# A change to a kernel

A Trainium2 kernel in Tile. Each change is traced through the code before it is run; then its result is given, and at the end why.

## The inputs

From the reference program:

~~~python
D_MODEL = 1024
BATCH = 1
SEQ = 256
DEPTH = 1
GRID_W = 64
CTX_LEN = 256
MLA_HEADS = 8
MLA_NOPE = 64
MLA_ROPE = 32
MLA_QK = MLA_NOPE + MLA_ROPE
MLA_V = 64
Q_LORA = 384
KV_LORA = 256
NA_HEADS = 8
NA_DIM = 64
NA_WIN_H = 8
NA_WIN_W = 16
MIX_WIDTH = MLA_HEADS * MLA_V + NA_HEADS * NA_DIM
Q_COLS = Q_LORA + NA_HEADS * NA_DIM
KV_COLS = KV_LORA + MLA_ROPE + 2 * NA_HEADS * NA_DIM
N_GROUPS = 4
EXPERTS_PER_GROUP = 4
N_EXPERTS = N_GROUPS * EXPERTS_PER_GROUP
TOP_K_IN_GROUP = 2
D_EXPERT = 512
Q_BLOCK = 128
ROPE_THETA = 10000.0
NORM_EPS = 1e-6
MASK_VALUE = -1e30
CHUNK = 64
D_MIX = D_MODEL
HEAD_DIM = 64
N_HEADS_A = 8
N_HEADS_B = 8
D_A = N_HEADS_A * HEAD_DIM
D_B = N_HEADS_B * HEAD_DIM
SG_BLOCK = 128
D_FF = 2816
CONV_W = 3
EPS = 1e-6
D_IN = 2 * D_A + 3 * D_B + N_HEADS_B
_drawn_inputs = setup_inputs
def setup_inputs(seed=0):
    out = dict(first_inputs(seed))
    for name, value in second_inputs(seed + 1).items():
        if name != "x":
            out[name + "_2"] = value
    return out
def setup_inputs(seed=0):
    import zlib
    import numpy as np
    out = dict(_drawn_inputs(seed))
    spreads = {}
    factors = {'b_mod': 2.728,
     'norm_attn_g': 8.0,
     'norm_ffn_g': 4.956,
     'q_a_norm_g': 8.0,
     'kv_a_norm_g': 8.0,
     'na_rel_bias': 4.467,
     'b_router_group': 8.0,
     'b_router_expert': 8.0,
     'norm_mix_g_2': 3.508,
     'sg_ln_g_2': 7.938,
     'norm_ffn_g_2': 11.191,
     'b_conv_2': 22.955,
     'norm_final_g_2': 21.554,
     'sg_b_2': 3.254}
    for name, (base, spread) in spreads.items():
        noise = np.random.default_rng([zlib.crc32(name.encode()), seed]).standard_normal(out[name].shape)
        drawn = base * np.exp(spread * noise) if base else spread * noise
        out[name] = __import__('jax').numpy.asarray(drawn.astype(out[name].dtype))
    for name, factor in factors.items():
        out[name] = (out[name] * factor).astype(out[name].dtype)
    return out
~~~

## The kernel

This version passes the check below. Parts that the changes do not touch are left out, as marked.

~~~python
import math
from contextlib import ExitStack
import numpy as np
import concourse.bass as bass
import concourse.tile as tile
from concourse import mybir
F32 = mybir.dt.float32
F32R = mybir.dt.float32r
I32 = mybir.dt.int32
AF = mybir.ActivationFunctionType
OP = mybir.AluOpType
AX = mybir.AxisListType
PSUM = bass.MemoryType.PSUM
P = 128
D = 1024
KD = 8
T = 256
# ... lines 18 to 23 left out
BW = 127
class Cols:
    def __init__(self):
        self.at, self.parts, self.n = {}, [], 0
# ... lines 28 to 32 left out
        self.at[name] = (self.n, self.n + a.shape[1])
# ... lines 34 to 37 left out
def _consts():
    c = Cols()
    f = np.float32
    c.add("ident", np.eye(P, dtype=f))
# ... lines 42 to 51 left out
    c.add("win", np.where(ok, 0.0, NEG).astype(f))
# ... lines 53 to 69 left out
    g = 2048 // (k * P)
    return a.reshape(m // g, g, P, k * P).transpose(0, 2, 1, 3).reshape(m // g, P, 2048)
def _kmaj(w):
    k, n = w.shape[0] // P, w.shape[1]
    g = 2048 // n
    return w.reshape(k // g, g, P, n).transpose(0, 2, 1, 3).reshape(k // g, P, 2048)
# ... lines 76 to 81 stand in the diff
def layout(i):
    g = {k: np.asarray(v) for k, v in i.items()}
    out = {}
    out["consts"] = _consts().array()
    v = Cols()
    cc = np.stack([g["c"][0], g["c_ctx"]], axis=-1)
    v.add("cond", cc.reshape(KD, P, 2).transpose(1, 0, 2))
    v.add("b_mod", _col(g["b_mod"][0]))
    for n in ("norm_attn_g", "norm_ffn_g", "q_a_norm_g", "kv_a_norm_g", "norm_mix_g_2", "norm_ffn_g_2"):
# ... lines 91 to 110 left out
    uq = g["w_uq"][0].reshape(3, P, 768).transpose(1, 0, 2).reshape(P, 2304)
# ... lines 112 to 126 left out
    out["relb"] = np.tile(rb.reshape(1, -1), (64, 1))
# ... lines 128 to 150 left out
def build(tc, xT, cT, consts, vec, wmod, wA, relb, wE, wC, sgw, sgb, sgln, gfin, out, dbg=None):
# ... lines 152 to 154 left out
    mm = nc.tensor.matmul
    dbg = dbg or {}
    def dump(name, ap):
        if name in dbg:
            nc.sync.dma_start(dbg[name], ap)
    with ExitStack() as top:
        def pool(st, name, bufs=1, side="left", **kw):
            return st.enter_context(tc.tile_pool(name=name, bufs=bufs, side=side, reuse_waits="tile", **kw))
        cp = pool(top, "cp")
        wp = pool(top, "wp", bufs=WPB)
# ... lines 165 to 170 stand in the diff
        C = cp.tile([P, consts.shape[1]], F32, name="C")
        nc.gpsimd.dma_start(V, vec)
        nc.gpsimd.dma_start(C, consts)
        ones = cp.tile([P, P], F32, name="ones")
        nc.vector.memset(ones, 1.0)
        eps = cp.tile([P, 1], F32, name="eps")
        nc.vector.memset(eps, EPS)
        def vv(name):
            a, b = vat[name]
            return V[:, a:b]
        def cst(name, rows=P):
            a, b = cat[name]
            return C[:rows, a:b]
        ident = cst("ident")
        cnt = [0]
        def nm_(base):
            cnt[0] += 1
            return f"{base}{cnt[0]}"
        def bank():
            return psp.tile([P, 512], F32, name=nm_("b"), tag="b")
# ... lines 191 to 193 left out
        def queue(d):
            if last[0] is not None:
                tc.add_manual_dep(d.ins, last[0].ins.name, order_only, reason="loads in order")
            last[0] = d
            return d
        def load(src, n=2048, pl=None):
            t = (pl or rawp).tile([P, 2048], F32, name=nm_("raw"), tag="raw")
            queue(nc.sync.dma_start(t[:, :n], src[:, :n]))
            return t
        splitpools = [wp]
        turn = [0]
        def split(src, n=2048, pl=None):
            raw = load(src, n, pl)
            out = []
            for a in range(0, n, 1024):
                b = min(a + 1024, n)
                pl = splitpools[turn[0] % len(splitpools)]
                turn[0] += 1
                h = pl.tile([P, 1024], F32R, name=nm_("wh"), tag="wh")
                l = pl.tile([P, 1024], F32R, name=nm_("wl"), tag="wl")
                nc.scalar.copy(h[:, : b - a], raw[:, a:b])
                nc.vector.tensor_sub(l[:, : b - a], raw[:, a:b], h[:, : b - a])
                out.append((h, l))
            return out
        def pairhl(name):
            return (ho.tile([P, KD, T], F32R, name=name + "H", tag="tH"), ho.tile([P, KD, T], F32R, name=name + "L", tag="tL"))
        def mm3(ps, a, b, start, stop):
            (ah, al), (bh, bl) = a, b
            mm(ps, ah, bh, start=start, stop=False)
            mm(ps, ah, bl, start=False, stop=False)
            mm(ps, al, bh, start=False, stop=stop)
# ... lines 225 to 227 left out
        def square_sum(acc_, m, src, pl, tag):
            if m == 0:
                nc.scalar.activation(acc_, src, AF.Square)
            else:
                sq = pl.tile([P, acc_.shape[-1]], F32, name=nm_("sq"), tag=tag)
                nc.scalar.activation(sq, src, AF.Square)
                nc.vector.tensor_add(acc_, acc_, sq)
        def rstd_cols(sums, n, col):
            nb = sums.shape[-1] // P
            pc = bank()
            for b in range(nb):
                mm(pc[:, b:b + 1], sums[:, b * P:(b + 1) * P], ones[:, 0:1], start=True, stop=True)
            nc.scalar.activation(col, pc[:, :nb], AF.Sqrt, bias=eps, scale=1.0 / n)
            nc.vector.reciprocal(col, col)
        def spread(col):
            nb = col.shape[-1]
            pb = bank()
            for b in range(nb):
                mm(pb[:, b * P:(b + 1) * P], col[:, b:b + 1].to_broadcast([P, P]), ident, start=True, stop=True)
            return pb
        sr = ExitStack()
        with ExitStack() as sa:
            ap = pool(sa, "ap")
            big = pool(sr, "big", bufs=BIG, side="right")
            def bigt(shape, name, dt=F32):
                n = int(np.prod(shape[1:]))
                t = big.tile([P, 2048], dt, name=name, tag="raw")
                t = t[:shape[0], :n]
                if len(shape) == 3:
                    return t.rearrange("p (a b) -> p a b", a=shape[1])
                if len(shape) == 4:
                    return t.rearrange("p (a b c) -> p a b c", a=shape[1], b=shape[2])
                return t
            mod = ap.tile([P, 16, 2], F32, name="mod")
            mod2 = cp.tile([P, 32], F32, name="mod2")
            sil = ap.tile([P, KD, 2], F32, name="sil")
            nc.scalar.activation(sil, vv("cond").rearrange("p (k r) -> p k r", r=2), AF.Silu)
            acc = ap.tile([P, 2048], F32, name="acc")
            kvHL = pairhl("kv")
            kvH, kvL = [w.rearrange("p k t -> p (k t)")[:, :1024].rearrange("p (m n) -> p m n", m=2) for w in kvHL]
            qH, qL = [w.rearrange("p k t -> p (k t)")[:, 1024:1792].rearrange("p (m n) -> p m n", m=3) for w in kvHL]
            def modcols(rows, dst, r):
                pt = bank()
                for i in range(4):
                    nc.tensor.transpose(pt[:, i * P:(i + 1) * P], rows[:, i * P:(i + 1) * P], ident)
                src = pt.rearrange("p (i j w) -> p j i w", i=4, w=32)[:, :, :, 0:r]
                nc.vector.tensor_copy(dst.rearrange("p (j i) r -> p j i r", i=4), src)
            def mod_step(i):
                raw = load(wmod[8 + i])
                sc = sil[:, i % 8, 0:1]
                if i % 8 == 0:
# ... lines 279 to 296 stand in the diff
                CX = load(cT.rearrange("p k t -> p (k t)")).rearrange("p (k t) -> p k t", k=KD)
                sums = pp.tile([P, 512], F32, name="sumsA")
                for k in range(KD):
                    square_sum(sums[:, :T], k, X[:, k], pr, "sq")
                    square_sum(sums[:, T:], k, CX[:, k], pr, "sq")
                col = pp.tile([P, 4], F32, name="colA")
                rstd_cols(sums, D, col)
                pb = spread(col)
                xn = [bigt([P, 4, 512], f"xn{i}") for i in range(2)]
                for k in range(KD):
                    d = xn[k // 4][:, k % 4]
                    nc.vector.tensor_mul(d[:, :T], X[:, k], pb[:, :T])
                    nc.vector.tensor_mul(d[:, T:], CX[:, k], pb[:, T:])
                pm = bank()
                for k in range(KD):
                    raw = load(wmod[k])
                    for j in range(4):
                        mm(pm[32 * j:32 * j + 2], sil[:, k, :], raw[:, j * 512:(j + 1) * 512], start=k == 0, stop=k == KD - 1)
                rows = ap.tile([P, 512], F32, name="rows", tag="rows")
                nc.vector.memset(rows, 0.0)
                for j in range(4):
                    nc.vector.tensor_copy(rows[32 * j:32 * j + 2], pm[32 * j:32 * j + 2])
                modcols(rows, mod, 2)
                nc.vector.tensor_add(mod, mod, vv("b_mod")[:, 0:16].unsqueeze(2).to_broadcast([P, 16, 2]))
                G = pp.tile([P, KD, 2], F32, name="G")
                nc.vector.scalar_tensor_tensor(G, mod[:, 8:16], 1.0, vv("norm_attn_g").unsqueeze(2).to_broadcast([P, KD, 2]),
                                               op0=OP.add, op1=OP.mult)
                hHt = [bigt([P, 4, 512], f"hH{i}", F32R) for i in range(2)]
                hLt = [bigt([P, 4, 512], f"hL{i}", F32R) for i in range(2)]
                hH = [hHt[k // 4][:, k % 4] for k in range(KD)]
                hL = [hLt[k // 4][:, k % 4] for k in range(KD)]
                for k in range(KD):
                    d = xn[k // 4][:, k % 4]
                    nc.vector.tensor_scalar(d[:, :T], d[:, :T], G[:, k, 0:1], mod[:, k, 0:1], op0=OP.mult, op1=OP.add)
                    nc.gpsimd.tensor_scalar(d[:, T:], d[:, T:], G[:, k, 1:2], mod[:, k, 1:2], op0=OP.mult, op1=OP.add)
                    nc.scalar.copy(hH[k], d)
                    nc.vector.tensor_sub(hL[k], d, hH[k])
                def proj(hl, o, n, width=P):
                    ps = bank()
                    h, l = hl
                    for k in range(KD):
# ... lines 338 to 369 stand in the diff
                nc.vector.tensor_mul(kr[0:32, 0:T], ps[0:32, 0:T], rt[0:32])
                nc.vector.tensor_mul(t1, ps[32:64, 0:T], rt[32:64])
                nc.vector.tensor_add(kr[0:32, 0:T], kr[0:32, 0:T], t1)
                nc.vector.tensor_copy(kr[0:32, T:], ps[0:32, T:])
                for h in range(8):
                    nc.gpsimd.tensor_copy(KM[h // 4][64:96, h % 4], kr[0:32])
                nc.gpsimd.memset(NQ, 0.0)
                pv = [bank() for _ in range(4)]
                for c in range(4):
# ... lines 379 to 384 stand in the diff
                        s = slice(kk * 512, (kk + 1) * 512)
                        for b in range(4):
                            tb = slice(b * P, (b + 1) * P)
                            mm3(pv[b], (hH[k][:, tb], hL[k][:, tb]), (h[:, s], l[:, s]), k == 0, k == KD - 1)
                for b in range(4):
                    nc.scalar.copy(NV[:, b], pv[b])
                for c in range(2):
                    for j, hl in enumerate(split(wA[5 + c])):
                        ps = proj(hl, 0, T)
                        for hh in range(2):
                            rw = slice(64 * hh, 64 * hh + 64)
                            nc.scalar.activation(NQ[rw, 2 * c + j, hh], ps[rw, :T], AF.Copy, scale=0.125)
                    mod_step(2 + 2 * c)
                    for j, hl in enumerate(split(wA[3 + c])):
                        ps = proj(hl, 0, 512)
                        nc.scalar.copy(NK[:, 2 * c + j], ps)
                    mod_step(3 + 2 * c)
            ar = pool(sa, "ar", bufs=2)
# ... lines 403 to 454 stand in the diff
                    mm3(ps, (h, l), (kvH[:, k], kvL[:, k]), k == 0, k == 1)
# ... lines 456 to 503 stand in the diff
            ready = []
            def moe_next():
                i = moe_q[0]
                moe_q[0] += 1
                if i % (NBIG + RAW) >= NBIG:
                    return load(moe_chunk(i))
                t = big.tile([P, 2048], F32, name=nm_("raw"), tag="raw")
                d = queue(nc.sync.dma_start(t, moe_chunk(i)))
                n = i - (NBIG + RAW)
# ... lines 513 to 544 stand in the diff
            col = bp.tile([P, 2], F32, name="colB")
            rstd_cols(sums, D, col)
            rstd = spread(col)
            G2 = bp.tile([P, KD], F32, name="G2")
            nc.vector.scalar_tensor_tensor(G2, mod2[:, 16:24], 1.0, vv("norm_ffn_g"), op0=OP.add, op1=OP.mult)
            H2 = bigt([P, KD, T], "H2")
            lg = bank()
            wr = vv("w_router").rearrange("p (k n) -> p k n", n=20)
            for k in range(KD):
                nc.vector.scalar_tensor_tensor(H2[:, k], X[:, k], G2[:, k:k + 1], rstd[:, :T], op0=OP.mult, op1=OP.mult)
                nc.scalar.activation(H2[:, k], H2[:, k], AF.Identity, bias=mod2[:, 8 + k:9 + k])
                mm(lg[:20, :T], wr[:, k], H2[:, k], start=k == 0, stop=k == KD - 1)
            lgs = bp.tile([20, T], F32, name="lgs")
            nc.vector.tensor_scalar(lgs, lg[:20, :T], vv("b_router")[0:20], None, op0=OP.add)
            lt = bank()
            for b in range(2):
                nc.tensor.transpose(lt[:, b * 20:(b + 1) * 20], lgs[:, b * P:(b + 1) * P], ident[:20, :20])
            L3 = bp.tile([P, 2, 20], F32, name="L3")
            nc.vector.tensor_copy(L3, lt[:, :40].rearrange("p (b n) -> p b n", b=2))
            hTH, hTL = [w.rearrange("p k t -> p (k t)").rearrange("p (b d) -> p b d", b=2) for w in pairhl("hT")]
            for b in range(2):
                for g in range(2):
                    tk = bank()
                    for k in range(4):
                        nc.tensor.transpose(tk[:, k * P:(k + 1) * P], H2[:, 4 * g + k, b * P:(b + 1) * P], ident)
                    o = slice(g * 512, (g + 1) * 512)
                    nc.scalar.copy(hTH[:, b, o], tk)
# ... lines 572 to 574 left out
            def bc(ap_, n):
                return ap_.unsqueeze(len(ap_.shape)).to_broadcast(list(ap_.shape) + [n])
            prio = cst("prio").unsqueeze(1).to_broadcast([P, 2, 4])
# ... lines 578 to 604 left out
            m2 = small([2], "m2")
# ... lines 606 to 619 left out
            nc.vector.tensor_mul(comb, gb, pe.unsqueeze(2).to_broadcast([P, 2, 4, 4]))
            nc.vector.tensor_mul(sel, gb, oh.unsqueeze(2).to_broadcast([P, 2, 4, 4]))
# ... lines 622 to 624 left out
            mm(rk[:, 0:16], cst("before"), sel[:, 0], start=True, stop=True)
            mm(rk[:, 16:32], ones, sel[:, 0], start=True, stop=False)
            mm(rk[:, 16:32], cst("before"), sel[:, 1], start=False, stop=True)
            mm(rk[:, 32:48], ones, sel[:, 0], start=True, stop=False)
            mm(rk[:, 32:48], ones, sel[:, 1], start=False, stop=True)
# ... lines 630 to 632 left out
            nc.vector.tensor_reduce(most, rk[:, 32:48], axis=AX.X, op=OP.max)
# ... lines 634 to 636 left out
            nc.vector.scalar_tensor_tensor(place, sel, -1000.0, rank, op0=OP.mult, op1=OP.add)
            S = bigt([P, 2, NE * CAP], "S", F32R).rearrange("p b (e s) -> p b e s", s=CAP)
            slot = cst("slot")
            for q in range(4):
                for b in range(2):
                    nc.vector.tensor_tensor(S[:, b, 4 * q:4 * q + 4], bc(place[:, b, 4 * q:4 * q + 4], CAP),
                                            slot.unsqueeze(1).to_broadcast([P, 4, CAP]), op=OP.is_equal)
            dump("comb", comb)
            dump("S", S.bitcast(F32))
            over = small([2, 16], "over")
            nc.vector.tensor_scalar(over, rank, float(CAP), None, op0=OP.is_ge)
            nc.vector.tensor_mul(over, over, comb)
            ovT = bp.tile([16, T], F32, name="ovT")
            ot = bank()
            for b in range(2):
                nc.tensor.transpose(ot[:16, b * P:(b + 1) * P], over[:, b], ident)
# ... lines 653 to 658 stand in the diff
                    r.append(ready.pop(0) if ready else moe_next())
                return r
            xe = None
            for p in range(8):
                if p % 2 == 0:
                    xe = bigt([P, KD, T], f"xe{p}")
                    for k in range(KD):
# ... lines 666 to 668 left out
                        for b in range(2):
                            rhs = S[:, b, 2 * p:2 * p + 4].rearrange("p e s -> p (e s)")
                            mm(o, hTH[:, b, k * P:(k + 1) * P], rhs, start=b == 0, stop=False)
                            mm(o, hTL[:, b, k * P:(k + 1) * P], rhs, start=False, stop=b == 1)
                        if k % 2 == 1:
                            nc.scalar.copy(xe[:, k - 1:k + 1], ps.rearrange("p (k t) -> p k t", k=2))
                o0 = (p % 2) * P
                aux = bank()
                for b in range(2):
                    Sp = S[:, b, 2 * p:2 * p + 2].rearrange("p e s -> p (e s)").bitcast(F32)
                    nc.tensor.transpose(aux[:, b * P:(b + 1) * P], Sp, ident)
                for b in range(2):
                    Sp = S[:, b, 2 * p:2 * p + 2].rearrange("p e s -> p (e s)").bitcast(F32)
                    mm(aux[:, 256:272], Sp, comb[:, b], start=b == 0, stop=b == 1)
                ST = br.tile([P, T], F32R, name=f"ST{p}", tag="ST")
                nc.vector.tensor_copy(ST, aux[:, :T])
# ... lines 685 to 687 left out
                def pairmm(ps, c0):
                    for hf in range(2):
                        wa, wb = next_pair()
                        for kk in range(4):
                            k = 4 * hf + kk
                            s = slice(kk * 512, (kk + 1) * 512)
                            la = mm(ps[0:64], xe[:, k, o0:o0 + 64], wa[:, s], start=k == 0, stop=k == KD - 1)
                            lb = mm(ps[64:128], xe[:, k, o0 + 64:o0 + 128], wb[:, s], start=k == 0, stop=k == KD - 1)
                        used.extend((la, lb))
                pg = bank()
# ... lines 698 to 703 stand in the diff
                pt = bank()
                for f in range(4):
                    nc.tensor.transpose(pt[:, f * P:(f + 1) * P], sg[:, f * P:(f + 1) * P], ident)
                hd = br.tile([P, 4, P], F32, name=f"hd{p}", tag="hd")
                nc.scalar.copy(hd, pt.rearrange("p (f t) -> p f t", f=4))
                pd = [bank(), bank()]
                for hf in range(2):
                    wa, wb = next_pair()
                    for ff in range(2):
                        f = 2 * hf + ff
                        for n in range(2):
                            s = slice(ff * D + n * 512, ff * D + (n + 1) * 512)
                            la = mm(pd[n][0:64], hd[:, f, 0:64], wa[:, s], start=f == 0, stop=f == 3)
                            lb = mm(pd[n][64:128], hd[:, f, 64:128], wb[:, s], start=f == 0, stop=f == 3)
                    used.extend((la, lb))
                yH = wp.tile([P, D], F32R, name=f"yH{p}", tag="wh")
                yL = wp.tile([P, D], F32R, name=f"yL{p}", tag="wl")
                for n in range(2):
# ... lines 722 to 737 stand in the diff
            with tc.If(n_most > CAP):
                with tc.For_i(0, NE, 1) as e:
                    cr = br.tile([P, T], F32, name="cr", tag="cr", bufs=1)
                    nc.gpsimd.dma_start(cr, ovD[bass.ds(e, 1)].to_broadcast([P, T]))
                    def dload(c):
                        t = rawp.tile([P, 2048], F32, name=f"fw{c}", tag="raw")
                        nc.sync.dma_start(t, wE[bass.ds(e, 1), c].rearrange("o p n -> p (o n)"))
                        return t
                    hid = br.tile([P, 4, T], F32, name="hid", tag="hid", bufs=1)
                    wg = [dload(0), dload(1)]
                    for f in range(4):
                        pg = bank()
                        for k in range(KD):
                            s = slice((k % 4) * 512 + f * P, (k % 4) * 512 + (f + 1) * P)
                            mm(pg[:, :T], wg[k // 4][:, s], H2[:, k], start=k == 0, stop=k == KD - 1)
                        nc.scalar.activation(hid[:, f], pg[:, :T], AF.Silu)
                    wu = [dload(2), dload(3)]
                    for f in range(4):
                        pu = bank()
                        for k in range(KD):
                            s = slice((k % 4) * 512 + f * P, (k % 4) * 512 + (f + 1) * P)
                            mm(pu[:, :T], wu[k // 4][:, s], H2[:, k], start=k == 0, stop=k == KD - 1)
# ... lines 760 to 762 left out
                    for m in range(KD):
                        ps = bank()
                        for f in range(4):
                            s = slice((f % 2) * D + m * P, (f % 2) * D + (m + 1) * P)
                            mm(ps[:, :T], wd[f // 2][:, s], hid[:, f], start=f == 0, stop=f == 3)
                        nc.vector.scalar_tensor_tensor(X[:, m], ps[:, :T], mod2[:, 24 + m:25 + m], X[:, m], op0=OP.mult, op1=OP.add)
        dump("x2", X)
        last[0] = None
        sr.close()
        with ExitStack() as sc:
# ... lines 773 to 807 left out
            def tokproj(c0):
                pw = [bank(), bank()]
                for c in range(2):
                    ch = csplit(c0 + c)
                    for kk in range(4):
# ... lines 813 to 815 left out
                        for b in range(2):
                            tb = slice(b * P, (b + 1) * P)
# ... lines 818 to 836 left out
            pqs = [proj2(hl) for hl in pre]
# ... lines 838 to 876 left out
            pt = bank()
# ... lines 878 to 918 left out
            def gate_tok():
                pw = tokproj(8)
                for b in range(2):
                    nc.scalar.activation(va[:, b * 8:(b + 1) * 8].rearrange("p g d -> p (g d)"), pw[b], AF.Gelu,
                                         scale=rzc[:, b:b + 1])
# ... lines 924 to 936 left out
            for j in range(4):
                rs = cr.tile([P, 4], F32, name=nm_("rs"), tag="rs", bufs=3)
                nm = cr.tile([P, 4], F32, name=nm_("nm"), tag="nm", bufs=3)
# ... lines 940 to 954 left out
                pts = []
                for hh in range(2):
                    pT = bank()
                    for i in range(3):
                        b, kb = (0, 0) if i == 0 else (1, i - 1)
                        nc.tensor.transpose(pT[:, i * P:(i + 1) * P], prs[b][:, hh, kb * P:(kb + 1) * P], ident)
                    pS = cr.tile([P, 384], F32, name=nm_("pSc"), tag="pS", bufs=4)
                    nc.scalar.copy(pS, pT[:, :384])
                    pts.append(pS)
                po = bank()
                for i in range(3):
                    for hh in range(2):
# ... lines 967 to 969 left out
                        kb = 1 if i == 2 else 0
# ... lines 971 to 1011 left out
            for k in range(KD):
                hf = cr.tile([P, T], F32, name=f"hfd{k}", tag="hf")
# ... lines 1014 to 1042 left out
            def ff_down(i, m):
# ... lines 1044 to 1046 left out
                for b in range(2):
                    tb = slice(b * P, (b + 1) * P)
# ... lines 1049 to 1088 left out
~~~

## The check

Each version is built for the chip and then run in the instruction-level simulator with its race detector on. The run must end, and the outputs must be finite and agree with the reference within bounds. A version can fail by a data race, a semaphore race, a deadlock, NaN or inf, wrong values, a read of memory that it has not written, or a refusal by the build. The simulator fills memory that was never written with NaN and refuses most reads of bytes that still belong to an earlier tile. Tile gives a tile its slot at its first write; tiles of one tag take their slots in the order in which the code first writes them, while other ready work may be reordered; a deadlock over slots is found when the kernel is built.

## Change 1, to the kernel above

~~~diff
--- before.py
+++ after.py
@@ -76,6 +76,8 @@
 def _pad(a):
     return np.concatenate([a, np.zeros((P, 2048 - a.shape[1]), a.dtype)], axis=1)[None]
 VEC_AT = {}
+LEAD = 2
+MANUAL = {mybir.EngineType.PE}
 WPB = 2
 RAW = 4
 BIG = 12
@@ -165,6 +167,7 @@
         ho = pool(top, "ho")
         rawp = pool(top, "rawp", bufs=RAW, side="right")
         psp = top.enter_context(tc.tile_pool(name="psp", bufs=8, space=PSUM))
+        top.enter_context(tc.manual_schedule(engines=MANUAL))
         X = cp.tile([P, KD, T], F32, name="X")
         nc.sync.dma_start(X, xT)
         V = cp.tile([P, vec.shape[1]], F32, name="V")
@@ -279,18 +282,19 @@
                     nc.vector.tensor_scalar(acc, raw, sc, None, op0=OP.mult)
                 else:
                     nc.vector.scalar_tensor_tensor(acc, raw, sc, acc, op0=OP.mult, op1=OP.add)
-                if i % 8 == 7:
-                    hf = i // 8
-                    pm = bank()
-                    for j in range(4):
-                        mm(pm[32 * j:32 * j + 1], ones[:, 0:1], acc[:, j * 512:(j + 1) * 512], start=True, stop=True)
-                    rows = ap.tile([P, 512], F32, name=f"rows{hf}", tag="rows")
-                    nc.gpsimd.memset(rows, 0.0)
-                    for j in range(4):
-                        nc.vector.tensor_copy(rows[32 * j:32 * j + 1], pm[32 * j:32 * j + 1])
-                    m2 = mod2[:, hf * 16:(hf + 1) * 16]
-                    modcols(rows, m2.unsqueeze(2), 1)
-                    nc.vector.tensor_add(m2, m2, vv("b_mod")[:, 16 + hf * 16:32 + hf * 16])
+            def mod_end(hf):
+                pm = bank()
+                for j in range(4):
+                    mm(pm[32 * j:32 * j + 1], ones[:, 0:1], acc[:, j * 512:(j + 1) * 512], start=True, stop=True)
+                rows = ap.tile([P, 512], F32, name=f"rows{hf}", tag="rows")
+                nc.gpsimd.memset(rows, 0.0)
+                for j in range(4):
+                    nc.vector.tensor_copy(rows[32 * j:32 * j + 1], pm[32 * j:32 * j + 1])
+                return rows
+            def mod_cols(hf, rows):
+                m2 = mod2[:, hf * 16:(hf + 1) * 16]
+                modcols(rows, m2.unsqueeze(2), 1)
+                nc.vector.tensor_add(m2, m2, vv("b_mod")[:, 16 + hf * 16:32 + hf * 16])
             with ExitStack() as sp:
                 pp = pool(sp, "pp")
                 pr = pool(sp, "pr", bufs=2)
@@ -338,32 +342,44 @@
                         s = slice(o + k * width, o + (k + 1) * width)
                         mm3(ps[:width, :n], (h[:, s], l[:, s]), (hH[k][:, :n], hL[k][:, :n]), k == 0, k == KD - 1)
                     return ps
-                def latent(chunks, n, g, dim, tag, H, L):
-                    m = len(chunks)
-                    lat = pp.tile([P, m, n], F32, name=f"lat{tag}")
-                    sl = pp.tile([P, n], F32, name=f"sl{tag}")
-                    for i, hl in enumerate(chunks):
-                        ps = proj(hl, 0, n)
-                        nc.scalar.copy(lat[:, i], ps[:, :n])
-                        square_sum(sl, i, ps[:, :n], pr, "sql")
-                    c = pp.tile([P, n // P], F32, name=f"col{tag}")
-                    rstd_cols(sl, dim, c)
-                    r = spread(c)
-                    for i in range(m):
-                        nc.vector.scalar_tensor_tensor(lat[:, i], lat[:, i], g[:, i:i + 1], r[:, :n], op0=OP.mult, op1=OP.mult)
-                        nc.scalar.copy(H[:, i], lat[:, i])
-                        nc.vector.tensor_sub(L[:, i], lat[:, i], H[:, i])
+                class Latent:
+                    def __init__(self, m, n, g, dim, tag, H, L):
+                        self.m, self.n, self.g, self.dim, self.tag, self.H, self.L = m, n, g, dim, tag, H, L
+                        self.lat = pp.tile([P, m, n], F32, name=f"lat{tag}")
+                        self.sl = pp.tile([P, n], F32, name=f"sl{tag}")
+                    def part(self, i, hl):
+                        ps = proj(hl, 0, self.n)
+                        nc.scalar.copy(self.lat[:, i], ps[:, :self.n])
+                        square_sum(self.sl, i, ps[:, :self.n], pr, "sql")
+                    def stats(self):
+                        self.c = pp.tile([P, self.n // P], F32, name=f"col{self.tag}")
+                        rstd_cols(self.sl, self.dim, self.c)
+                    def finish(self):
+                        r = spread(self.c)
+                        lat, H, L = self.lat, self.H, self.L
+                        for i in range(self.m):
+                            nc.vector.scalar_tensor_tensor(lat[:, i], lat[:, i], self.g[:, i:i + 1], r[:, :self.n], op0=OP.mult, op1=OP.mult)
+                            nc.scalar.copy(H[:, i], lat[:, i])
+                            nc.vector.tensor_sub(L[:, i], lat[:, i], H[:, i])
                 QM = bigt([96, 8, T], "QM")
                 KM = [bigt([96, 4, 512], f"KM{i}") for i in range(2)]
                 VM = bigt([P, 4, 512], "VM")
                 NQ = bigt([P, 4, 2, T], "NQ")
                 NK = bigt([P, 4, 512], "NK")
                 NV = bigt([P, 4, 512], "NV")
-                latent(split(wA[0]), 512, vv("kv_a_norm_g"), 256, "kv", kvH, kvL)
-                ch = split(wA[1])
-                ch2 = split(wA[2], 1536)
-                latent(ch + ch2[:1], T, vv("q_a_norm_g"), 384, "q", qH, qL)
-                ps = proj(ch2[1], 0, 512, 64)
+                kvl = Latent(2, 512, vv("kv_a_norm_g"), 256, "kv", kvH, kvL)
+                ql = Latent(3, T, vv("q_a_norm_g"), 384, "q", qH, qL)
+                for i, hl in enumerate(split(wA[0])):
+                    kvl.part(i, hl)
+                for i, hl in enumerate(split(wA[1])):
+                    ql.part(i, hl)
+                    if i == 0:
+                        kvl.stats()
+                kvl.finish()
+                ch = split(wA[2], 1536)
+                ql.part(2, ch[0])
+                ps = proj(ch[1], 0, 512, 64)
+                ql.stats()
                 kr = pp.tile([64, 512], F32, name="kr")
                 t1 = pp.tile([32, T], F32, name="t1")
                 rt = cst("ropeT")
@@ -379,6 +395,8 @@
                     if c % 2 == 0:
                         ch = split(wA[7 + c // 2])
                         mod_step(c // 2)
+                    if c == 1:
+                        ql.finish()
                     h, l = ch[c % 2]
                     for kk in range(2):
                         k = 2 * c + kk
@@ -403,52 +421,72 @@
             oH, oL = pairhl("o")
             win = cst("win")
             def softmax(ps, n):
-                nm = ar.tile([P, 1], F32, name=nm_("nm"), tag="nm", bufs=4)
+                nm = ar.tile([P, 1], F32, name=nm_("nm"), tag="nm", bufs=3)
                 nc.vector.tensor_reduce(nm, ps, axis=AX.X, op=OP.max, negate=True)
-                rs = ar.tile([P, 1], F32, name=nm_("rs"), tag="rs", bufs=4)
+                rs = ar.tile([P, 1], F32, name=nm_("rs"), tag="rs", bufs=3)
                 pt = ar.tile([P, 512], F32, name=nm_("P"), tag="P", bufs=3)
                 nc.scalar.activation(pt[:, :n], ps, AF.Exp, bias=nm, accum_out=rs)
                 nc.vector.reciprocal(rs, rs)
                 nc.vector.tensor_scalar(pt[:, :n], pt[:, :n], rs, None, op0=OP.mult)
                 return pt
-            def attn_pair(pair, na):
+            class Unit:
+                def __init__(self, pair, na, b, hh, group):
+                    self.pair, self.na, self.b, self.hh, self.group = pair, na, b, hh, group
+                def scores(self):
+                    pair, b, hh = self.pair, self.b, self.hh
+                    h = 2 * pair + hh
+                    tb = slice(b * P, (b + 1) * P)
+                    ps = bank()
+                    if self.na:
+                        bt = ar.tile([P, 4, 64], F32, name=nm_("bt"), tag="bt", bufs=4)
+                        for r in range(2):
+                            src = bass.AP(relb.tensor, offset=(h * 7 + 3 - 2 * b - r) * BW + 63, ap=[[56 * BW - 1, 64], [BW, 4], [1, 64]])
+                            nc.gpsimd.dma_start(bt[64 * r:64 * r + 64], src)
+                        nc.gpsimd.tensor_add(bt, bt, win.unsqueeze(1).to_broadcast([P, 4, 64]))
+                        mm(ps, NQ[:, pair, hh, tb], NK[:, pair], start=True, stop=True)
+                        nc.vector.tensor_add(ps[:, :T], ps[:, :T], bt.rearrange("p r c -> p (r c)"))
+                    else:
+                        mm(ps, QM[:, h, tb], KM[h // 4][:, h % 4], start=True, stop=True)
+                    self.p = softmax(ps, 512)
+                def turn(self):
+                    pt = bank()
+                    for kb in range(4):
+                        nc.tensor.transpose(pt[:, kb * P:(kb + 1) * P], self.p[:, kb * P:(kb + 1) * P], ident)
+                    self.pS = ar.tile([P, 512], F32, name=nm_("pS"), tag="pS", bufs=4)
+                    nc.scalar.copy(self.pS, pt)
+            def values(ua, ub):
+                pair, b, na = ua.pair, ua.b, ua.na
+                tb = slice(b * P, (b + 1) * P)
                 Vt = NV if na else VM
                 po = bank()
-                for b in range(2):
-                    tb = slice(b * P, (b + 1) * P)
-                    pts = []
-                    for hh in range(2):
-                        h = 2 * pair + hh
-                        ps = bank()
-                        if na:
-                            bt = ar.tile([P, 4, 64], F32, name=nm_("bt"), tag="bt", bufs=4)
-                            for r in range(2):
-                                src = bass.AP(relb.tensor, offset=(h * 7 + 3 - 2 * b - r) * BW + 63, ap=[[56 * BW - 1, 64], [BW, 4], [1, 64]])
-                                nc.gpsimd.dma_start(bt[64 * r:64 * r + 64], src)
-                            nc.gpsimd.tensor_add(bt, bt, win.unsqueeze(1).to_broadcast([P, 4, 64]))
-                            mm(ps, NQ[:, pair, hh, tb], NK[:, pair], start=True, stop=True)
-                            nc.vector.tensor_add(ps[:, :T], ps[:, :T], bt.rearrange("p r c -> p (r c)"))
-                        else:
-                            mm(ps, QM[:, h, tb], KM[h // 4][:, h % 4], start=True, stop=True)
-                        pr_ = softmax(ps, 512)
-                        pt = bank()
-                        for kb in range(4):
-                            nc.tensor.transpose(pt[:, kb * P:(kb + 1) * P], pr_[:, kb * P:(kb + 1) * P], ident)
-                        pS = ar.tile([P, 512], F32, name=nm_("pS"), tag="pS", bufs=4)
-                        nc.scalar.copy(pS, pt)
-                        pts.append(pS)
-                    for kb in range(4):
-                        for hh in range(2):
-                            h = 2 * pair + hh
-                            mm(po[64 * hh:64 * hh + 64, tb], Vt[:, kb, h * 64:(h + 1) * 64], pts[hh][:, kb * P:(kb + 1) * P], start=kb == 0, stop=kb == 3)
+                for kb in range(4):
+                    for u in (ua, ub):
+                        h = 2 * pair + u.hh
+                        mm(po[64 * u.hh:64 * u.hh + 64, :P], Vt[:, kb, h * 64:(h + 1) * 64], u.pS[:, kb * P:(kb + 1) * P], start=kb == 0, stop=kb == 3)
                 c = pair + (4 if na else 0)
-                nc.scalar.copy(oH[:, c], po[:, :T])
-                nc.vector.tensor_sub(oL[:, c], po[:, :T], oH[:, c])
-            for pair in range(4):
-                attn_pair(pair, True)
-                mod_step(6 + pair)
-            ukv = split(wA[9])
-            for j in range(4):
+                nc.scalar.copy(oH[:, c, tb], po[:, :P])
+                nc.vector.tensor_sub(oL[:, c, tb], po[:, :P], oH[:, c, tb])
+            def attend(na, fills, every=None):
+                us = [Unit(pair, na, b, hh, None) for pair in range(4) for b in range(2) for hh in range(2)]
+                fills = list(fills)
+                n = len(us)
+                done = 0
+                for i in range(LEAD):
+                    us[i].scores()
+                for i, u in enumerate(us):
+                    if i + LEAD < n:
+                        us[i + LEAD].scores()
+                    want = -(-len(fills) * (i + 1) // n)
+                    while done < want:
+                        fills[done]()
+                        done += 1
+                    u.turn()
+                    if i % 2 == 0 and i:
+                        values(us[i - 2], us[i - 1])
+                    if every:
+                        every(i)
+                values(us[n - 2], us[n - 1])
+            def ukv_k(j):
                 ps = bank()
                 for k in range(2):
                     h, l = [w[:, j * P:(j + 1) * P] for w in ukv[k]]
@@ -456,48 +494,74 @@
                 for hh in range(2):
                     hd = 2 * j + hh
                     nc.scalar.copy(KM[hd // 4][0:64, hd % 4], ps[64 * hh:64 * hh + 64])
-            for b in range(4):
+            def ukv_v(b):
                 ps = bank()
                 tb = slice(b * P, (b + 1) * P)
                 for k in range(2):
                     h, l = [w[:, 512:1024] for w in ukv[k]]
                     mm3(ps, (kvH[:, k, tb], kvL[:, k, tb]), (h, l), k == 0, k == 1)
                 nc.scalar.copy(VM[:, b], ps)
-            uq = split(wA[10], 1536) + split(wA[11], 768)
-            pqs = [[bank(), bank()] for _ in range(2)]
-            for (h, l), lo in zip(uq, (0, 1024, 1536)):
-                hi = lo + (512 if lo == 1024 else 1024 if lo == 0 else 768)
+            pqs = {}
+            def uq_part(i):
+                if i == 0:
+                    uqs.extend(split(wA[10], 1536))
+                    for b in range(2):
+                        for g in range(2):
+                            pqs[b, g] = bank()
+                if i == 2:
+                    uqs.extend(split(wA[11], 768))
+                (h, l), lo, hi = uqs[i], (0, 1024, 1536)[i], (1024, 1536, 2304)[i]
                 for k in range(3):
                     for g in range(2):
-                        x, y = max(lo, k * 768 + g * 384), min(hi, k * 768 + (g + 1) * 384)
+                        d = k * 768 + g * 384
+                        x, y = max(lo, d), min(hi, d + 384)
                         if x < y:
-                            d = k * 768 + g * 384
                             for b in range(2):
                                 tb = slice(b * P, (b + 1) * P)
-                                mm3(pqs[b][g][:, x - d:y - d], (qH[:, k, tb], qL[:, k, tb]), (h[:, x - lo:y - lo], l[:, x - lo:y - lo]),
+                                mm3(pqs[b, g][:, x - d:y - d], (qH[:, k, tb], qL[:, k, tb]), (h[:, x - lo:y - lo], l[:, x - lo:y - lo]),
                                     k == 0, k == 2)
             cs = cst("cos").rearrange("p (b f) -> p b f", b=2)
             sn = cst("sin").rearrange("p (b f) -> p b f", b=2)
-            for b in range(2):
-                tb = slice(b * P, (b + 1) * P)
+            qts = {}
+            def uq_rope(b, g):
                 cb = cs[:, b:b + 1].to_broadcast([P, 4, 16])
                 sb_ = sn[:, b:b + 1].to_broadcast([P, 4, 16])
-                for g in range(2):
-                    pq = pqs[b][g]
-                    qt = ar.tile([P, 4, 96], F32, name=nm_("qt"), tag="qt", bufs=1)
-                    src = pq[:, 0:384].rearrange("p (h c) -> p h c", c=96)
-                    nc.scalar.copy(qt[:, :, 0:64], src[:, :, 0:64])
-                    x1, x2 = src[:, :, 64:80], src[:, :, 80:96]
-                    for lo, ca, cb_, op in ((64, cb, sb_, OP.subtract), (80, sb_, cb, OP.add)):
-                        ta = ar.tile([P, 4, 16], F32, name=nm_("ta"), tag="ta")
-                        tb_ = ar.tile([P, 4, 16], F32, name=nm_("tb"), tag="tb")
-                        nc.vector.tensor_mul(ta, x1, ca)
-                        nc.vector.tensor_mul(tb_, x2, cb_)
-                        nc.vector.tensor_tensor(qt[:, :, lo:lo + 16], ta, tb_, op=op)
-                    pt = bank()
-                    for j in range(4):
-                        nc.tensor.transpose(pt[:96, j * P:(j + 1) * P], qt[:, j], ident)
-                    gate = nc.scalar.activation(QM[:, 4 * g:4 * g + 4, tb], pt[:96].rearrange("p (j t) -> p j t", j=4), AF.Copy, scale=96 ** -0.5)
+                qt = ar.tile([P, 4, 96], F32, name=nm_("qt"), tag="qt", bufs=2)
+                src = pqs[b, g][:, 0:384].rearrange("p (h c) -> p h c", c=96)
+                nc.scalar.copy(qt[:, :, 0:64], src[:, :, 0:64])
+                x1, x2 = src[:, :, 64:80], src[:, :, 80:96]
+                for lo, ca, cb_, op in ((64, cb, sb_, OP.subtract), (80, sb_, cb, OP.add)):
+                    ta = ar.tile([P, 4, 16], F32, name=nm_("ta"), tag="ta", bufs=1)
+                    tb_ = ar.tile([P, 4, 16], F32, name=nm_("tb"), tag="tb", bufs=1)
+                    nc.vector.tensor_mul(ta, x1, ca)
+                    nc.vector.tensor_mul(tb_, x2, cb_)
+                    nc.vector.tensor_tensor(qt[:, :, lo:lo + 16], ta, tb_, op=op)
+                qts[b, g] = qt
+            gates = []
+            def uq_turn(b, g):
+                pt = bank()
+                for j in range(4):
+                    nc.tensor.transpose(pt[:96, j * P:(j + 1) * P], qts[b, g][:, j], ident)
+                gates.append(nc.scalar.activation(QM[:, 4 * g:4 * g + 4, b * P:(b + 1) * P], pt[:96].rearrange("p (j t) -> p j t", j=4), AF.Copy,
+                                                  scale=96 ** -0.5))
+            uqs = []
+            ukv = split(wA[9])
+            F = lambda f, *a: (lambda: f(*a))
+            order = [(0, 0), (0, 1), (1, 0), (1, 1)]
+            fills = [F(ukv_k, j) for j in range(4)] + [F(ukv_v, b) for b in range(4)] + [F(uq_part, i) for i in range(3)]
+            fills += [F(lambda: [uq_rope(*x) for x in order[:2]])]
+            fills += [F(lambda: [uq_turn(*order[0]), uq_rope(*order[2])]), F(lambda: [uq_turn(*order[1]), uq_rope(*order[3])])]
+            fills += [F(uq_turn, *order[2]), F(uq_turn, *order[3])]
+            rows_ = []
+            def na_every(i):
+                if i % 4 == 3:
+                    mod_step(6 + i // 4)
+                if i == 9:
+                    rows_.append(mod_end(0))
+                if i == 11:
+                    mod_cols(0, rows_[0])
+            attend(True, fills, na_every)
+            gate = gates[-1]
             NBIG = BIG - 4
             moe_q = [0]
             used = []
@@ -513,32 +577,27 @@
                 tc.add_manual_dep(d.ins, (used[n] if n >= 0 else gate).ins.name, complete, reason="prefetch")
                 return t
             ready.extend(moe_next() for _ in range(NBIG))
-            for pair in range(4):
-                attn_pair(pair, False)
-                mod_step(10 + pair)
-            mod_step(14)
+            ws = {}
+            def w_out_tile(c0, ks, m, then=None):
+                if m % 4 == 0:
+                    ws[c0] = split(wA[c0 + m // 4])
+                h, l = ws[c0][(m % 4) // 2]
+                ps = bank()
+                for i, k in enumerate(ks):
+                    s = slice((m % 2) * 512 + i * P, (m % 2) * 512 + (i + 1) * P)
+                    mm3(ps[:, :T], (h[:, s], l[:, s]), (oH[:, k], oL[:, k]), i == 0, i == 3)
+                nc.vector.scalar_tensor_tensor(X[:, m], ps[:, :T], mod2[:, m:m + 1], X[:, m], op0=OP.mult, op1=OP.add)
+            attend(False, [F(w_out_tile, 12, range(4, 8), m) for m in range(8)], lambda i: mod_step(10 + i // 3) if i % 3 == 2 and i < 15 else None)
             mod_step(15)
+            rows_.append(mod_end(1))
+            mod_cols(1, rows_[1])
             dump("oH", oH.bitcast(F32))
-            dump("mod2", mod2)
-            def w_out_half(c0, ks):
-                for c in range(2):
-                    sp_ = split(wA[c0 + c])
-                    for j in range(4):
-                        m = 4 * c + j
-                        h, l = sp_[j // 2]
-                        ps = bank()
-                        for i, k in enumerate(ks):
-                            s = slice((j % 2) * 512 + i * P, (j % 2) * 512 + (i + 1) * P)
-                            mm3(ps[:, :T], (h[:, s], l[:, s]), (oH[:, k], oL[:, k]), i == 0, i == 3)
-                        nc.vector.scalar_tensor_tensor(X[:, m], ps[:, :T], mod2[:, m:m + 1], X[:, m], op0=OP.mult, op1=OP.add)
-                        yield m
-            for m in w_out_half(12, range(4, 8)):
-                pass
         sb = ExitStack()
         bp = pool(sb, "bp")
         br = pool(sb, "br", bufs=2)
         sums = bp.tile([P, T], F32, name="sums")
-        for m in w_out_half(14, range(0, 4)):
+        for m in range(8):
+            w_out_tile(14, range(0, 4), m)
             square_sum(sums, m, X[:, m], br, "sqs")
         dump("x1", X)
         with sb:
@@ -653,6 +712,18 @@
             nc.vector.tensor_copy(ovT, ot[:16, :T])
             ovD = tc.dram_tile([16, T], F32, name="ovD")
             nc.gpsimd.dma_start(ovD, ovT)
+            pend = None
+            def combine(yH, yL, ST):
+                for m in range(KD):
+                    if m % 2 == 0:
+                        ps = bank()
+                    o = ps[:, (m % 2) * T:(m % 2 + 1) * T]
+                    mm(o, yH[:, m * P:(m + 1) * P], ST, start=True, stop=False)
+                    mm(o, yL[:, m * P:(m + 1) * P], ST, start=False, stop=True)
+                    if m % 2 == 1:
+                        for mi in (m - 1, m):
+                            nc.vector.scalar_tensor_tensor(X[:, mi], ps[:, (mi % 2) * T:(mi % 2 + 1) * T], mod2[:, 24 + mi:25 + mi], X[:, mi],
+                                                           op0=OP.mult, op1=OP.add)
             def next_pair():
                 r = []
                 for _ in range(2):
@@ -698,6 +769,8 @@
                 pairmm(pg, 0)
                 pu = bank()
                 pairmm(pu, 2)
+                if pend:
+                    combine(*pend)
                 sg = br.tile([P, 512], F32, name=f"sg{p}", tag="sg")
                 nc.scalar.activation(sg, pg, AF.Silu)
                 nc.vector.scalar_tensor_tensor(sg, sg, wt, pu, op0=OP.mult, op1=OP.mult)
@@ -722,16 +795,8 @@
                     o = slice(n * 512, (n + 1) * 512)
                     nc.scalar.copy(yH[:, o], pd[n])
                     nc.vector.tensor_sub(yL[:, o], pd[n], yH[:, o])
-                for m in range(KD):
-                    if m % 2 == 0:
-                        ps = bank()
-                    o = ps[:, (m % 2) * T:(m % 2 + 1) * T]
-                    mm(o, yH[:, m * P:(m + 1) * P], ST, start=True, stop=False)
-                    mm(o, yL[:, m * P:(m + 1) * P], ST, start=False, stop=True)
-                    if m % 2 == 1:
-                        for mi in (m - 1, m):
-                            nc.vector.scalar_tensor_tensor(X[:, mi], ps[:, (mi % 2) * T:(mi % 2 + 1) * T], mod2[:, 24 + mi:25 + mi], X[:, mi],
-                                                           op0=OP.mult, op1=OP.add)
+                pend = (yH, yL, ST)
+            combine(*pend)
             pre = split(wC[0])
             last[0] = None
             n_most = nc.values_load(mosti[0:1, 0:1], min_val=0, max_val=T)
~~~

### Trace

1. Hunks in order.
- `LEAD = 2`, `MANUAL = {PE}`; `tc.manual_schedule(engines=MANUAL)` opened after `psp` (tag "b", 8 banks).
- `mod_step` tail moves into `mod_end(hf)` / `mod_cols(hf, rows)`: reads `acc`, writes `rows`, `mod2`, two banks.
- `latent` becomes `Latent.part/stats/finish`; calls interleave with `split(wA[0..2])` (tags "wh"/"wl", `WPB = 2`); `ql.finish()` moves into the `pv` loop at `c == 1`.
- `nm`, `rs` go from 4 to 3 bufs; `attn_pair` becomes `Unit.scores/turn`, `values`, `attend`; `po` per (pair, b).
- `ukv_k`, `ukv_v`, `uq_part`, `uq_rope`, `uq_turn` become 16 fills; `qt` 2 bufs, `ta`/`tb` 1 buf; `ukv = split(wA[9])` precedes `attend(True, ...)`.
- `w_out_tile` becomes 8 fills of `attend(False, ...)`; `mod_step(10..14)` by lambda.
- `combine` is deferred by one `p` through `pend`; holds `yH`, `yL` (in `wp`) and `ST`.

2. `manual_schedule`: the Trainium skill does not say what it does. The name and `MANUAL` suggest TensorE keeps the written order; the slot counts below assume that stricter reading.

3. Latents and the two "wh"/"wl" slots. `split(wA[0])` fills both; `kvl.part(0/1)` read them; `split(wA[1])` reuses them, read by `ql.part(0/1)`; `split(wA[2], 1536)` gives `ch[0]` (1024 columns) and `ch[1]` (512), read by `ql.part(2, ch[0])` and `proj(ch[1], 0, 512, 64)` (8 × 64 = 512). Every reader is written before the next split, so no cycle. `kvl.stats()` follows both `kvl.part` calls; `ql.stats()` follows `ql.part(2, ...)`. `ql.finish()` takes one bank beside the four `pv`: 5 of 8, and `pp` is still open. Outside `ql.finish()`, `qH` is first read in `uq_part`, later.

4. `acc` lifetime, first half. `mod_step(0..1)` in the `pv` loop, `2..5` in the NQ/NK loop. `na_every` runs `mod_step(6 + i // 4)` at `i % 4 == 3`:
- i = 3: step 6; i = 7: step 7; i = 9: `mod_end(0)`; i = 11: step 8, then `mod_cols(0, rows_[0])`; i = 15: step 9.
Does step 8 (`tensor_scalar(acc, raw, ...)`, overwrite) precede the read of the first sum? `mod_end(0)` reads `acc` at i = 9, after step 7 and before step 8. `mod_cols` reads `rows`, not `acc`. Closed by `if i == 9:`.

5. Second half. The lambda fires at i = 2, 5, 8, 11, 14 with `10 + i // 3` = 10, 11, 12, 13, 14; then `mod_step(15)`, `mod_end(1)`, `mod_cols(1, ...)`. All 16 steps occur once, in order. `w_out_tile` reads `mod2[:, m:m + 1]`, m < 8, written by `mod_cols(0)` in the earlier `attend`. `mod2[:, 16:32]` is read only after `mod_cols(1)`. Tag "rows" has one slot; each `rows` is read by `modcols` before the next memset.

6. Fill order in `attend(True)`: 4 + 4 + 3 + 1 + 2 + 2 = 16 fills, n = 16, `want = i + 1`: one per trip. i = 0–3 `ukv_k`, 4–7 `ukv_v`, 8–10 `uq_part`, 11 two ropes, 12 turn(0,0)+rope(1,0), 13 turn(0,1)+rope(1,1), 14–15 turns. `ukv` holds both "wh" slots until i = 7; `split(wA[10], 1536)` at i = 8 then takes both; `split(wA[11], 768)` at i = 10 waits for `uqs[0]`, last read at i = 8. `qt` (2 slots): rope(1,0) is written after `uq_turn(0,0)` reads the first tile. Sound.

7. Banks while `pqs` is live. At i = 8: scores of unit 9 (earlier) and 10, four `pqs`, `pt` of turn 8, `po`: 8 at most if none were released. Score banks free after the Exp, which needs a "P" slot and an "rs" slot. At i = 10: four `pqs`, ps11, ps12, `pt`, `po` = 8. At i = 12: `pqs[1,0]`, `pqs[1,1]`, ps13, ps14, two `pt`, `po` = 7; the first two `pqs` free through rope readers, which need no bank. It fits.

8. Tag "P", 3 bufs, `LEAD = 2`: at trip i, `us[i + 2].scores()` writes P(i+2) while P(i), P(i+1) are live; its slot belonged to P(i−1), read by turn i−1, written earlier. Tag "pS", 4 bufs: `values(us[i-2], us[i-1])` at even i follows turn i, so three are live; pS(i) reuses pS(i−4), consumed at trip i−2. The last `values(us[14], us[15])` covers pair 3, b = 1. Each (pair, b) has its own `po`, with heads on partitions 0–63 and 64–127, different quadrants. `oH[:, c, tb]` is fully covered for c = 0..7.

9. `uq_part` start flags. Pieces with `d = k*768 + g*384`:
- part 0 [0, 1024): k0g0 [0,384), k0g1 [384,768), both `start`; k1g0 [768,1024) → columns 0–256.
- part 1 [1024, 1536): k1g0 columns 256–384; k1g1 whole.
- part 2 [1536, 2304): k2g0, k2g1.
Each bank gets one `start=True`, covering all 384 columns. `hi` = 1024, 1536, 2304 equals the old values. No other tile shares a live bank.

10. `attend(False)`: 8 fills, `want = ceil((i+1)/2)`, so tile m runs at i = 2m. Key `ws[12]` takes `wA[12]` at m = 0 and `wA[13]` at m = 4, after m = 3 read the old pair. It reads `oH[:, 4..7]`, finished by the NA `attend`. `w_out_tile(14, ...)` uses `wp`, `rawp`, `psp`, `X`, `mod2`, `oH` and `oL`, all in outer pools.

11. Raw slots (`RAW = 4`). `ready.extend(moe_next() for _ in range(NBIG))` takes i = 0..7, all below `NBIG = 8`, so from `big`; `rawp` stays free. These eight need slots of `big` (12): `QM`, `KM0`, `KM1`, `VM` stay live through MLA; `xn`, `hHt`, `hLt` (6) are dead; `NQ`, `NK`, `NV` free when NA ends. 4 + 8 = 12. The loads are chained ahead of `load(wA[12])`, and wait on `gates[-1]`, the last NA fill; none needs anything from MLA. No cycle.

12. `combine(*pend)` in trip p sits after both `pairmm`. Live: `yH/yL(p−1)`, one slot each of two; `yH(p)` is written later into the other. `ST` in `br` (bufs 2): ST(p−1) and ST(p) live; ST(p+1) reuses ST(p−1), read at trip p. Banks: `aux` (until `wt` is taken, lines 685 to 687 left out), `pg`, `pu`, plus four `ps` = 7. The final `combine(*pend)` covers p = 7 before `pre = split(wC[0])`, whose second tile waits for it. `start=True` on odd m clears bits only after the even m group ended.

13. Space: `qt` grows 1536 B; `ta`, `tb` shrink 256 B each; the total cannot be formed. `Latent` tiles keep their sizes. Lines 773 to 1088 are mostly left out and also fall under the manual order; tags there cannot be counted.

14. Weighing: no fault follows from the printed lines. The riskiest new access is the deferred read of `acc` by `mod_end(0)`, closed by `if i == 9:` lying between steps 7 and 8; the tightest count is 8 banks at i = 8 to 10. The remaining risk is a slot deadlock under the fixed TensorE order in unprinted code, then SBUF space. The forecast is a pass.

Verdict before the run: it passes the check (chance of passing: 66 in 100).

### Result

The version deadlocked.

~~~text
DeadlockException: Deadlock detected!
Tile rows1_2120 (needed by I-2121, InstMemset from kernel.py::290) is waiting for a slot of tag 'rows' of pool 'ap' (bufs=1); all of that tag's slots are held by rows0_1354.
Tile oH_937 (needed by I-1076, InstTensorCopy from kernel.py::467) is waiting for a slot of tag 'tH' of pool 'ho' (bufs=1); all of that tag's slots are held by kvH_93.
Tile bt258_1516 (needed by I-1517, InstDMACopy from kernel.py::444) is waiting for a slot of tag 'bt' of pool 'ar' (bufs=4); all of that tag's slots are held by bt206_1317, bt214_1361, bt225_1411, bt244_1466.
Tile b205_1316 (needed by I-1321, InstMatmult from kernel.py::446) is waiting for a slot of tag 'b' of pool 'psp' (bufs=8); all of that tag's slots are held by b143_1067, b161_1140, b178_1209, b198_1276, b199_1277, b200_1278, b201_1279, b204_1305.
If the tiles on a line above must be live at the same time, raise bufs= for their tag or give some of them another tag.
  line 1150, in kernel: with tile.TileContext(nc, **TCARGS) as tc:
~~~

## Trying a fix

The `oH` line is the root: `pairhl` gives `kvH` and `oH` the single `tH` slot. `kvH` also holds `qH`, which `uq_part(2)` reads at i = 10, yet `values` writes `oH` from i = 2. Until then every `po` waits: i = 2, 4, 6, 8 leave four banks held (likely b143, b161, b178, b204), beside `pqs` b198 to b201. All 8 are taken, so unit 11's score bank b205 has none at i = 9. Under `manual_schedule` TensorE cannot pass that matmul to reach `uq_part(2)`. The `bt` and `rows` lines follow from the stop. Moving these reads into `attend(True, fills, na_every)` set it off. The latents need storage apart from `oH`. Two `ho` buffers would add 16 KiB; `big` has the room in its 12 slots.

~~~diff
--- before.py
+++ after.py
@@ -267,7 +267,7 @@
             nc.scalar.activation(sil, vv("cond").rearrange("p (k r) -> p k r", r=2), AF.Silu)
             acc = ap.tile([P, 2048], F32, name="acc")
-            kvHL = pairhl("kv")
-            kvH, kvL = [w.rearrange("p k t -> p (k t)")[:, :1024].rearrange("p (m n) -> p m n", m=2) for w in kvHL]
-            qH, qL = [w.rearrange("p k t -> p (k t)")[:, 1024:1792].rearrange("p (m n) -> p m n", m=3) for w in kvHL]
+            kvHL = [bigt([P, 2048], "kv" + s, F32R) for s in ("H", "L")]
+            kvH, kvL = [w[:, :1024].rearrange("p (m n) -> p m n", m=2) for w in kvHL]
+            qH, qL = [w[:, 1024:1792].rearrange("p (m n) -> p m n", m=3) for w in kvHL]
             def modcols(rows, dst, r):
                 pt = bank()
~~~

`oH` and `oL` find `ho` empty, so each `po` drains at once. In `big`, NK's first write meets four hH/hL tiles, two kv tiles, KM0, KM1, NQ and NV: 11 of 12 with `xn` dead. After NA the kv tiles are dead, and four MLA tiles plus eight prefetches make 12. No pool grows. The risk is a second fault hidden by this one: TensorE order in unprinted lines. A pass is more likely than not. Chance of passing: 77 in 100.

The patched version passed the check.

The pass shows that separate storage for the latents removes the cycle, and that the `rows` and `bt` lines named no second fault. The try's sentence that moving the reads set the stop off is not right as it stands. Left after the NA part, with one `po` per (pair, b), the reads would have met all eight banks held. Moved as they are, but with one `po` per pair, they would have met only two held `po` at `uq_part(2)`. It is the larger number of `po`, together with the fixed TensorE order, that closes the cycle. That order is inferred from the name `manual_schedule` and fits the message: the matmuls of `uq_part(1)` and `uq_part(2)` need no new bank, yet they do not run past the wait for b205. The patched version was not run on a chip. It cures the fault and gives up nothing of the change; `kvH` and `kvL` now take two of the 12 `big` slots until `uq_part(2)`. `hT` still shares `tH` with `oH`, but it is written after the last read of `oH`, so it needs no mending.

## Why change 1 failed

Tile gives a tile its slot at its first write, and a one-slot tag passes on only after the last reader of its holder. A reader of the holder must therefore never have to wait, through a fixed order or for a bank, on work that needs the waiting tile.

The earlier kernel shared the tag too, and its NA part also came before the `ukv` and `uq` matmuls. There NA took one `po` per pair, four in all, and the other four banks were enough for the `ukv` matmuls and then the four `pqs`, so the last read of `qH` could run and free the slot.

On a chip. The build stops while the instructions are being ordered, so no program exists and nothing reaches a chip.

The trace in hindsight. No step counted tags "tH"/"tL". Step 8 closed with "`oH[:, c, tb]` is fully covered for c = 0..7", checking coverage but not whether `oH` had a slot. The printed `pairhl`, and `ho = pool(top, "ho")` with default `bufs=1`, were enough to ask.

Step 6 listed the fills only against "wh" and `qt`. Step 7's "It fits" and "8 at most" counted a single `po`, assuming that each frees at once. At i = 8 three held `po` and four `pqs` leave one bank; `pt` of turn 8 uses and frees it, and the fourth `po` keeps it. The counts for i = 10 and i = 12 have the same gap. The pass forecast of step 14 falls with it. Step 14's "no fault follows from the printed lines" is false, and it placed the slot deadlock in unprinted code although the cycle lies in printed lines.

To carry over. When a change reorders work, or takes more banks for it, while the last readers of one tile stand after the first write of another, look through helper functions for a shared tag and its `bufs`. Then count every PSUM bank whose evacuation writes the waiting tile as held until that slot frees.
